# A change to a kernel

A Trainium2 kernel in Tile. Each change is traced through the code before it is run; then its result is given, and at the end why.

## The inputs

From the reference program:

~~~python
D_MODEL = 1024
BATCH = 1
SEQ = 1024
DEPTH = 1
GRID_W = 64
HEAD_DIM = 64
N_Q_HEADS = 8
N_KV_HEADS = 2
GQA_GROUP = N_Q_HEADS // N_KV_HEADS
ATTN_WIDTH = N_Q_HEADS * HEAD_DIM
KV_WIDTH = N_KV_HEADS * HEAD_DIM
Q_BLOCK = 128
AXIAL_DIM = HEAD_DIM // 2
ROPE_THETA = 10000.0
CHUNK = 128
N_GROUPS = 8
GMLP_WIDTH = 512
GROUP_DIM = GMLP_WIDTH // N_GROUPS
N_BRANCHES = 2
EPS = 1e-6
IN_SIZES = (ATTN_WIDTH, KV_WIDTH, KV_WIDTH, ATTN_WIDTH,
            GMLP_WIDTH, GMLP_WIDTH, GMLP_WIDTH, N_BRANCHES * D_MODEL)
IN_WIDTH = sum(IN_SIZES)
IN_SPLITS = tuple(int(s) for s in np.cumsum(IN_SIZES)[:-1])
kernel_name = "hybrid_gqa_axialrope_gmlp_gated_merge"
_drawn_inputs = setup_inputs
def setup_inputs(seed: int = 0) -> dict:
    key = jax.random.key(seed)
    ks = jax.random.split(key, 16)
    L = DEPTH
    nrm = lambda k, shape, fan: jax.random.normal(k, shape, jnp.float32) * (fan ** -0.5)
    return {
        "x": jax.random.normal(ks[0], (BATCH, SEQ, D_MODEL), jnp.float32),
        "norm_gain": 1.0 + 0.05 * jax.random.normal(ks[1], (L, D_MODEL), jnp.float32),
        "w_in": nrm(ks[2], (L, D_MODEL, IN_WIDTH), D_MODEL),
        "q_gain": 1.0 + 0.05 * jax.random.normal(ks[3], (L, HEAD_DIM), jnp.float32),
        "k_gain": 1.0 + 0.05 * jax.random.normal(ks[4], (L, HEAD_DIM), jnp.float32),
        "w_proj_attn": nrm(ks[5], (L, ATTN_WIDTH, D_MODEL), ATTN_WIDTH),
        "ln_v_gain": 1.0 + 0.05 * jax.random.normal(ks[6], (L, GMLP_WIDTH), jnp.float32),
        "ln_v_bias": 0.02 * jax.random.normal(ks[7], (L, GMLP_WIDTH), jnp.float32),
        "w_spatial": nrm(ks[8], (L, N_GROUPS, CHUNK, CHUNK), CHUNK),
        "b_spatial": 1.0 + 0.05 * jax.random.normal(ks[9], (L, N_GROUPS, CHUNK), jnp.float32),
        "w_proj_gmlp": nrm(ks[10], (L, GMLP_WIDTH, D_MODEL), GMLP_WIDTH),
        "b_merge": 0.02 * jax.random.normal(ks[11], (L, N_BRANCHES, D_MODEL), jnp.float32),
        "w_out": nrm(ks[12], (L, D_MODEL, D_MODEL), D_MODEL),
        "final_gain": 1.0 + 0.05 * jax.random.normal(ks[13], (D_MODEL,), jnp.float32),
    }
def setup_inputs(seed=0):
    import zlib
    import numpy as np
    out = dict(_drawn_inputs(seed))
    spreads = {}
    factors = {'q_gain': 8.0,
     'k_gain': 8.0,
     'w_proj_attn': 3.203,
     'ln_v_gain': 5.473,
     'ln_v_bias': 29.435,
     'b_spatial': 5.721,
     'b_merge': 8.0}
    for name, (base, spread) in spreads.items():
        noise = np.random.default_rng([zlib.crc32(name.encode()), seed]).standard_normal(out[name].shape)
        drawn = base * np.exp(spread * noise) if base else spread * noise
        out[name] = __import__('jax').numpy.asarray(drawn.astype(out[name].dtype))
    for name, factor in factors.items():
        out[name] = (out[name] * factor).astype(out[name].dtype)
    return out
~~~

## The kernel

This version passes the check below. Parts that the changes do not touch are left out, as marked.

~~~python
import math
from contextlib import ExitStack
import concourse.bass as bass
import concourse.tile as tile
from concourse import mybir
from concourse.masks import make_identity
from concourse._compat import with_exitstack
F32 = mybir.dt.float32
F32R = mybir.dt.float32r
F16 = mybir.dt.float16
AF = mybir.ActivationFunctionType
ALU = mybir.AluOpType
AX = mybir.AxisListType
P = 128
NT = 8
D = 1024
# ... lines 17 to 20 left out
W_VIN, W_Q, W_KV, W_TR, W_PROJ, W_OUT = 0, 4, 8, 10, 38, 46
C_GAIN, C_BM, C_LNG, C_LNB, C_BSP, C_QG, C_QGS, C_KG, C_KGS, C_COS, C_SIN, C_END = (
    0, 8, 24, 28, 32, 544, 608, 672, 736, 800, 1312, 1824)
@with_exitstack
def hybrid_block_kernel(
# ... lines 26 to 28 left out
    xT: bass.AP,
    wall: bass.AP,
    cst: bass.AP,
    fgr: bass.AP,
    wsp: bass.AP,
    out: bass.AP,
):
    nc = tc.nc
    act, dve, pool, pe = nc.scalar, nc.vector, nc.gpsimd, nc.tensor
    sb = ctx.enter_context(tc.tile_pool(name="sb", bufs=1))
    ps = ctx.enter_context(tc.tile_pool(name="ps", bufs=1, space=bass.MemoryType.PSUM))
# ... lines 40 to 52 stand in the diff
        return sb.tile([P, n], F32, tag=f"sm{n}", bufs=8 if n == 1 else 3, name=name)
    def const(shape, name, dt=F32):
        return sb.tile(shape, dt, tag=name, bufs=1, name=name)
    def ps_s(name):
        return ps.tile([P, 1024], F32, tag="S", bufs=3, name=name)
    def ps_o(name):
        return ps.tile([P, 512], F32, tag="o", bufs=1, name=name)
    def ps_z(name):
        return ps.tile([P, 512], F32, tag="z", bufs=1, name=name)
    def ps_oz(i, name):
        return (ps_z if i % 2 else ps_o)(name)
    def H(h):
        return slice(512 * h, 512 * h + 512)
    def C(c):
        return slice(128 * c, 128 * c + 128)
    def heads(ap):
        return ap.rearrange("p (h d) -> p h d", d=64)
    mhalf = const([P, 16], "mhalf")
# ... lines 71 to 75 left out
    cs = const([P, C_BSP], "cs")
    gain = cs[:, C_GAIN:C_GAIN + 8]
    ident = t2("ident")[:, 0:P]
    make_identity(nc, ident)
    identr = const([P, P], "identr", F32R)
    dve.tensor_copy(identr, ident)
    ones = t2("ones")[:, 0:P]
# ... lines 83 to 90 left out
    def split(hi, lo, raw, eng, eng_lo=dve):
        hi_part(eng, hi, raw)
        eng_lo.tensor_tensor(out=lo, in0=raw, in1=hi if hi.dtype == F16 else hi.bitcast(F32), op=ALU.subtract)
    def load_w(i, half, tag="wraw", bufs=4):
        raw = sb.tile([P, 512], F32, tag=tag, bufs=bufs, name=f"wraw{i}{half}")
        nc.sync.dma_start(out=raw, in_=wall[i, :, H(half)])
        return raw
    def stream_w(i, half, eng=pool, eng_lo=dve):
        raw = load_w(i, half)
        hi = sb.tile([P, 512], F32R, tag="wh", bufs=3, name=f"wh{i}{half}")
        lo = sb.tile([P, 512], F32R, tag="wl", bufs=3, name=f"wl{i}{half}")
        split(hi, lo, raw, eng, eng_lo)
        return hi, lo
    def power_rstd(dst, ssq, n, inv):
        dve.tensor_scalar(out=dst, in0=ssq, scalar1=inv, scalar2=EPS, op0=ALU.mult, op1=ALU.add)
        pool.tensor_tensor(out=dst, in0=dst, in1=mhalf[:, 0:n], op=ALU.pow)
# ... lines 107 to 119 stand in the diff
            if dt == 0 and i == 0:
                nc.scalar.dma_start(out=cs, in_=cst[:, 0:C_BSP])
            if dt == 0 and i != 1:
                first_w(i // 2)
        for r in cuts:
# ... lines 125 to 164 stand in the diff
        for j in range(2):
            dt = 2 * i + j
            if dt == 0:
# ... lines 168 to 174 stand in the diff
            elif j == 0:
                wh, wl = stream_w(W_KV + i // 2, i % 2, act)
# ... lines 177 to 198 stand in the diff
        src = kvb[b].rearrange("p (t e) -> p t e", e=256)
# ... lines 200 to 206 stand in the diff
        pt = ps_oz(len(nscale), f"us{name}")
        for i in range(n):
            pe.matmul(pt[:, 0:1], mscale.broadcast_to([P, P]), ss[:, i:i + 1], start=(i == 0), stop=(i == n - 1))
        sc = sb.tile([P, 2], F32, tag=tag, bufs=bufs, name=f"sc{name}")
        act.copy(sc[:, 1:2], pt[:, 0:1])
        pool.tensor_scalar(out=sc[:, 1:2], in0=sc[:, 1:2], scalar1=1.0, scalar2=1e-30, op0=ALU.mult, op1=ALU.add)
        pool.tensor_tensor(out=sc[:, 0:1], in0=sc[:, 1:2], in1=mhalf[:, 0:1], op=ALU.pow)
        pool.tensor_tensor(out=sc[:, 1:2], in0=sc[:, 1:2], in1=sc[:, 0:1], op=ALU.mult)
        pool.tensor_scalar(out=sc[:, 1:2], in0=sc[:, 1:2], scalar1=gsc[:, 1:2], scalar2=1.0, op0=ALU.mult, op1=ALU.mult)
        return sc
# ... lines 217 to 300 stand in the diff
        act.activation(t, t, AF.Tanh, scale=2.0 * GELU_C * 0.044715)
        dve.scalar_tensor_tensor(out=t, in0=t, scalar=1.0, in1=w, op0=ALU.add, op1=ALU.mult)
    def v_post(c, g):
        st = small(f"st{c}", 6)
        dve.bn_stats(st, g)
        mv = small(f"mv{c}", 2)
        dve.bn_aggr(mv, st)
        rs = small(f"rs{c}")
        power_rstd(rs, mv[:, 1:2], 1, 1.0)
        dve.tensor_scalar(out=g, in0=g, scalar1=mv[:, 0:1], scalar2=rs, op0=ALU.subtract, op1=ALU.mult)
        vh = sb.tile([P, 512], F32R, tag="wh", bufs=3, name=f"vh{c}")
        vl = sb.tile([P, 512], F32R, tag="wl", bufs=3, name=f"vl{c}")
        split(vh, vl, g, act)
        return vh, vl
    def spatial(c, vhl):
        vh, vl = vhl
        pt = ps_s(f"sp{c}")
# ... lines 318 to 321 left out
        for g2 in range(2):
            rows = slice(64 * g2, 64 * g2 + 64)
# ... lines 324 to 352 left out
    def q_post(g, qst):
# ... lines 354 to 357 left out
        for k in range(2):
            tt = 2 * g + k
            qs = t4("og", f"qs{tt}", F32R).rearrange("p (h d) -> p h d", d=128)
            act.copy(qs[:, :, 0:64], q4[:, k])
            dve.tensor_tensor(out=qs[:, :, 64:128], in0=q4[:, k], in1=qs[:, :, 0:64].bitcast(F32), op=ALU.subtract)
            full = ps_s(f"qtp{tt}") if QTP[g] == "s" else None
            for hh in range(2):
                if full is not None:
                    pt = full[:, H(hh)]
                else:
                    pt = {"o": ps_o, "z": ps_z, "S": ps_s}[QTP[g][hh]](f"qtp{tt}{hh}")
                for h in range(4):
                    pe.transpose(pt[:, C(h)].bitcast(F32R), qs[:, 4 * hh + h, :], identr)
                for i in range(2):
# ... lines 372 to 388 stand in the diff
    tabq = [tq[:, H(i)] for i in range(2)]
    nc.sync.dma_start(out=rtk[:, 0, :], in_=cst[:, C_COS:C_END])
    gq = t2("gq")
    nc.sync.dma_start(out=gq[:, 0:256], in_=cst[:, C_QG:C_QG + 256])
    dve.tensor_scalar(out=gq[:, 0:128], in0=gq[:, 0:128], scalar1=0.125, scalar2=None, op0=ALU.mult)
    for tab, o in (((rtk[:, 1, H(0)], rtk[:, 1, H(1)]), 128), (tabq, 0)):
        for half in range(2):
            dve.tensor_tensor(
                out=heads(tab[half]), in0=heads(rtk[:, 0, H(half)]),
                in1=gq[:, None, o + 64 * half:o + 64 * half + 64].broadcast_to([P, 8, 64]),
# ... lines 399 to 412 stand in the diff
    vab, dgv, vinv = (vscr[:, C(i)] for i in range(3))
    e2 = vscr[:, 384:448]
    dve.tensor_reduce(out=vab, in_=vn.rearrange("p (t e) -> p e t", e=128), axis=AX.X, op=ALU.max,
                      apply_absolute_value=True)
    vmx = small("vmx")
    pt = ps_o("vabT")
    pe.transpose(pt[:, 0:P], vab, identr.bitcast(F32))
    dve.tensor_reduce(out=vmx, in_=pt[:, 0:P], axis=AX.X, op=ALU.max)
    dve.tensor_scalar(out=vmx, in0=vmx, scalar1=1e-30, scalar2=None, op0=ALU.max)
    dve.tensor_scalar(out=dgv, in0=identr.bitcast(F32), scalar1=vmx, scalar2=None, op0=ALU.mult)
    pt = ps_z("vmxB")
    pe.matmul(pt[:, 0:P], ones, dgv, start=True, stop=True)
    dve.reciprocal(vinv, pt[:, 0:P])
    dve.tensor_tensor(out=e2, in0=identr[:, 0:64].bitcast(F32), in1=identr[:, 64:128].bitcast(F32), op=ALU.add)
    dve.tensor_tensor(out=vab.rearrange("p (v d) -> p v d", v=2), in0=pt[:, 0:P].rearrange("p (v d) -> p v d", v=2),
                      in1=e2[:, None, :].broadcast_to([P, 2, 64]), op=ALU.mult)
    vsc = const([P, 2], "vsc")
    dve.tensor_reduce(out=vsc, in_=vab.rearrange("p (v d) -> p v d", v=2), axis=AX.X, op=ALU.add)
    dve.tensor_scalar(out=vsc, in0=vsc, scalar1=1.0 / (PSCALE * VSCALE), scalar2=None, op0=ALU.mult)
    dve.tensor_tensor(out=v3, in0=v3, in1=vinv[:, None, :].broadcast_to([P, 8, 128]), op=ALU.mult)
    v4 = vn.rearrange("p (t h d) -> p t h d", h=2, d=64)
    act.activation(vS[:, :, :, 0:64], v4, AF.Copy, scale=VSCALE)
    dve.scalar_tensor_tensor(out=vS[:, :, :, 64:128], in0=v4, scalar=VSCALE, in1=vS[:, :, :, 0:64],
# ... lines 436 to 450 stand in the diff
        pt = ps_oz(t2k, f"ktp{t2k}")
        for s in range(2):
            for k in range(2):
                pe.transpose(pt[:, C(2 * s + k)].bitcast(F32R), khl[s][:, C(2 * t2k + k)], identr)
# ... lines 455 to 461 stand in the diff
                else:
                    act.copy(dst, src)
    qsts = {}
    def q_group(g):
        sp = ps_s(f"q{g}")
# ... lines 467 to 474 stand in the diff
    def all_scales():
        n = len(order)
        ss = const([P, n, 2], "wss")
        for i, o in enumerate(order):
            for h in range(2):
                raw = load_w(W_TR + base[o[0]] + int(o[1]), h)
                act.activation(raw, raw, AF.Square, accum_out=ss[:, i, h:h + 1])
        s1 = const([P, n], "wsum")
        dve.tensor_reduce(out=s1, in_=ss, axis=AX.X, op=ALU.add)
        pt = ps_o("wus")
        pe.matmul(pt[:, 0:n], mscale.broadcast_to([P, P]), s1, start=True, stop=True)
        s0 = const([P, n], "wsc0")
        dve.tensor_scalar(out=s1, in0=pt[:, 0:n], scalar1=1.0, scalar2=1e-30, op0=ALU.mult, op1=ALU.add)
        pool.tensor_tensor(out=s0, in0=s1, in1=mhalf[:, 0:n], op=ALU.pow)
        dve.tensor_tensor(out=s1, in0=s1, in1=s0, op=ALU.mult)
        dve.tensor_scalar(out=s1, in0=s1, scalar1=gsc[:, 1:2], scalar2=None, op0=ALU.mult)
        for i, o in enumerate(order):
            wsc[o] = s0[:, i:i + 1], s1[:, i:i + 1]
# ... lines 493 to 527 stand in the diff
                                 in1=bterm[:, t:t + 1, :].broadcast_to([P, 8, 128]),
                                 op0=ALU.mult, op1=ALU.add)
    def z_mm(o, ws, h):
        for dt in range(8):
            wh, wl = (ws[:, dt // 4, k, C(dt % 4)] for k in range(2))
            pe.matmul(o, wh, x16[dt][:, 0, H(h)], start=(dt == 0), stop=False)
            pe.matmul(o, wh, x16[dt][:, 1, H(h)], start=False, stop=False)
            pe.matmul(o, wl, x16[dt][:, 0, H(h)], start=False, stop=(dt == 7))
    def silu2(zp, sc, name):
        t = t2(f"{name}t")
        act.activation(t, zp, AF.Tanh, scale=sc)
        dve.scalar_tensor_tensor(out=t, in0=t, scalar=1.0, in1=zp, op0=ALU.add, op1=ALU.mult)
# ... lines 540 to 545 left out
    def fill_u(et, h, ws):
        zp = fill_bank(f"u{et}{h}")
        ws, sc = ws
# ... lines 549 to 556 left out
        ws, bsc[et] = ws
# ... lines 558 to 560 left out
    og, gat, bsc = {}, {}, {}
    def fill_a(et, h, ws):
        zp = fill_bank(f"ga{et}{h}")
        ws, sc = ws
# ... lines 565 to 574 left out
    avs = const([P, 4], "avs")
    T16 = {}
    WENG = (act, pool)
    GSP = (act, act)
    GLO = (dve, dve, dve, dve)
    PTAG = ("T16", "P", "P")
    QTAG = ("T16", "p16", "p16")
    LATE = (1, 5)
    PMIN, QMIN = 12, 12
    def scores(j, qt, h):
        sp = ps_s(f"s{j}{qt}{h}")
# ... lines 586 to 593 stand in the diff
        Pt = t4(PTAG[n % len(PTAG)] if n >= PMIN else "P", f"P{j}{qt}{h}")
        rsum = small(f"rsum{j}{qt}{h}")
        act.activation(Pt, sp, AF.Exp, bias=nm, accum_out=rsum)
        ri = small(f"ri{j}{qt}{h}")
        act.mul(ri, rsum, 1.0 / PSCALE)
        dve.reciprocal(ri, ri)
        p16 = t4(QTAG[n % len(QTAG)] if n >= QMIN else "p16", f"p16{j}{qt}{h}", F16, (P, 2048))
        hi, lo = p16[:, 0:1024], p16[:, 1024:2048]
        act.activation(hi, Pt, AF.Copy, scale=ri)
        dve.scalar_tensor_tensor(out=lo, in0=Pt, scalar=ri, in1=hi, op0=ALU.mult, op1=ALU.subtract)
        if h == 0:
            T16[j, qt] = sb.tile([P, 2, 16, 128], F16, tag="ptr", bufs=2, name=f"T{j}{qt}")
        nc.sync.dma_start_transpose(T16[j, qt][:, h], p16)
    def mix(j, qt):
        v = j // 2
        ot = ps_o(f"o{j}{qt}")
        T = T16[j, qt]
# ... lines 611 to 623 left out
    for i, (k, et, h) in enumerate(halves[ramp:]):
# ... lines 625 to 634 left out
    for i, f in enumerate(halves[:ramp]):
        run_fill(*f)
        if f[2]:
            prep_next()
        if i in late:
            q_post(late[i], qsts[late[i]])
    for n in range(32):
        if ramp + n in late:
            q_post(late[ramp + n], qsts[late[ramp + n]])
        for m in (2 * n + ahead, 2 * n + ahead + 1):
            if m < 64:
                scores(*hs[m])
        mix(*hs[2 * n][:2])
        for f in plan.get(n, []):
# ... lines 649 to 661 stand in the diff
    def proj_b(dt):
        yp = ps_s(f"yb{dt}")
# ... lines 664 to 670 stand in the diff
        def put(key, raw):
            i = count[0]
            count[0] += 1
            hi, lo = alloc(key, i)
            split(hi, lo, raw, e_hi[i % len(e_hi)], e_lo[i % len(e_lo)])
            for j in range(n):
                B.setdefault(key, []).append((hi[:, j, :], lo[:, j, :]))
        def sub(i, dst, u, v):
            e_sub[i].tensor_tensor(out=dst, in0=u, in1=v, op=ALU.subtract)
# ... lines 680 to 690 left out
    def seven(name, n, w, B, c, weights):
        def product(key, raw):
            hi, lo = weights(key, raw)
# ... lines 694 to 697 left out
        def add(dst, bank, other):
# ... lines 699 to 705 left out
        add(c[1][0], product("T3", a21), c[0][1])
        o = product("T1", s1)
        add(c[1][1], o, c[1][0])
        add(c[0][1], o, c[0][1])
        add(c[0][1], product("22", s2), c[0][1])
        yield
        add(c[1][0], product("T4", a22), c[1][0])
        yield
    def sums(a11, a12, a21, a22, s1, s2):
        dve.tensor_tensor(out=s1, in0=a21, in1=a22, op=ALU.add)
        dve.tensor_tensor(out=s2, in0=s1, in1=a11, op=ALU.subtract)
# ... lines 717 to 728 stand in the diff
    ALO = (dve, dve)
    XSUB = (dve, dve, dve, dve)
    XHI = (act, act)
    XLO = (dve, dve)
# ... lines 733 to 750 stand in the diff
        for r in range(2):
            dt = j + 4 * r
            for h in range(2):
                t = q[r, h] = xraw[dt][:, None, H(h)]
                dve.scalar_tensor_tensor(out=xraw[dt][:, H(h)], in0=xraw[dt][:, H(h)], scalar=gs[:, dt:dt + 1],
                                         in1=rB[:, H(h)], op0=ALU.mult, op1=ALU.mult)
        if j == 0:
            room = [x16[k][:, :, H(1)] for k in range(4)]
        elif j == 1:
            room = [t4("og", f"xf{j}{k}", F16, (P, 2048)).rearrange("p (n f t) -> p n f t", n=2, f=2) for k in range(2)]
            room = [t[:, n] for t in room for n in range(2)]
        else:
            t = sb.tile([P, 4, 2, 512], F16, tag="ptr", bufs=2, name=f"xf{j}")
# ... lines 764 to 780 left out
        for key, dt, h in (("11", j, 0), ("22", j + 4, 1), ("21", j + 4, 0)):
# ... lines 782 to 799 left out
            t = sb.tile([P, 2, 256], F32R, tag="wh", bufs=WHB, name=f"wp{b}{i}{key}")
# ... lines 801 to 805 left out
    def pair_weights(dt):
        t = t8("qT", 4, f"graw{dt}", F32)
        nc.sync.dma_start(out=t[:, 0, :], in_=wall[W_TR + 20 + dt])
        nc.sync.dma_start(out=t[:, 1, :], in_=wall[W_TR + 12 + dt])
        a21, a22, a11, a12 = (t[:, k, H(h)] for k in range(2) for h in range(2))
        ss = small(f"gss{dt}", 4)
        for i, t in enumerate((a21, a22, a11, a12)):
            act.activation(junk(f"gsq{dt}{i}"), t, AF.Square, accum_out=ss[:, i:i + 1])
        sc = unit_scale(ss, 4, f"g{dt}")
        return sums(a11, a12, a21, a22, t2(f"s1{dt}"), t2(f"s2{dt}")), sc
    def pair(dt, w, sc):
        def weights(key, raw):
# ... lines 818 to 854 stand in the diff
            hi, lo = t[:, 0, :], t[:, 1, :]
        elif dt < 6:
            t = t8("ptr", 2, f"yhl{dt}")
            hi, lo = t[:, 0, :], t[:, 1, :]
        else:
            hi, lo = (t4("T16", f"y{k}{dt}", F32R) for k in "hl")
        act.activation(hi, ys[dt], AF.Copy, scale=0.5)
        dve.scalar_tensor_tensor(out=lo, in0=ys[dt], scalar=0.5, in1=hi.bitcast(F32), op0=ALU.mult, op1=ALU.subtract)
        yhl[dt] = hi, lo
# ... lines 864 to 866 left out
    for step in MORDER.split():
# ... lines 868 to 877 left out
        elif step[0] == "g":
            gates[i] = pair(i, *pws.pop(i))
            try_merge(i)
        elif step[0] == "a":
            t = t8("qT", 4, f"ya{i}", F32)
            for k in range(2):
                yas[2 * i + k] = t[:, k, :]
            proj_pair(i, 0, GA, [yas[2 * i], yas[2 * i + 1]])
            for k in range(2):
                try_merge(2 * i + k)
# ... lines 888 to 894 stand in the diff
        dve.scalar_tensor_tensor(out=xn, in0=xn, scalar=rs, in1=fg, op0=ALU.mult, op1=ALU.mult)
        nc.sync.dma_start(out=out[C(tt), :], in_=xn)
    def finish_last(tt, h, o, ss):
        xn, y = xr[tt], sqy[:, 1, :]
        dve.tensor_tensor(out=xn[:, H(h)], in0=o, in1=xn[:, H(h)], op=ALU.add)
        act.activation(sqy[:, 0, H(h)], xn[:, H(h)], AF.Square, accum_out=ss[:, h:h + 1])
        if h == 0:
            dve.tensor_scalar(out=ss[:, 2:3], in0=ss[:, 0:1], scalar1=1.0 / D, scalar2=EPS, op0=ALU.mult, op1=ALU.add)
        else:
            dve.scalar_tensor_tensor(out=ss[:, 2:3], in0=ss[:, 1:2], scalar=1.0 / D, in1=ss[:, 2:3],
                                     op0=ALU.mult, op1=ALU.add)
# ... lines 906 to 908 left out
        pool.tensor_tensor(out=ss[:, 3:4], in0=ss[:, 2:3], in1=mhalf[:, 0:1], op=ALU.pow)
        act.activation(y[:, H(0)], y[:, H(0)], AF.Copy, scale=ss[:, 3:4])
        nc.scalar.dma_start(out=out[C(tt), H(0)], in_=y[:, H(0)])
        dve.tensor_scalar(out=y[:, H(1)], in0=y[:, H(1)], scalar1=ss[:, 3:4], scalar2=None, op0=ALU.mult)
        nc.sync.dma_start(out=out[C(tt), H(1)], in_=y[:, H(1)])
    for dt in range(EARLY, 8):
        out_weight(dt)
        split_y(dt)
    xr = [t4(tag, f"xr{i}") for i, tag in enumerate("P P p16 p16 rB".split())]
    xr4 = sb.tile([P, 4, 1024], F32, tag="vm", bufs=1, name="xr4")
# ... lines 919 to 925 stand in the diff
    def out_mm(sp, tt, dt, h):
        (yh, yl), (ph, pl) = yhl[dt], who[dt]
        mm3(sp, yh[:, C(tt)], yl[:, C(tt)], ph[:, H(h)], pl[:, H(h)], dt == 0, dt == 7)
    FIRST = 3
    sps = [ps_s(f"out{tt}") for tt in range(FIRST)]
    for dt in range(8):
        for tt in range(FIRST):
            for h in range(2):
                out_mm(sps[tt][:, H(h)], tt, dt, h)
    for tt in range(FIRST, 7):
        sps.append(ps_s(f"out{tt}"))
# ... lines 937 to 943 left out
    for tt in range(7):
# ... lines 945 to 948 left out
def _layout(a):
# ... lines 950 to 960 left out
    wall = np.concatenate([nat(slice(1792, 2304), 2), nat(slice(0, 512), 2), nat(slice(512, 768), 4),
# ... lines 962 to 975 left out
    cst = np.concatenate([
# ... lines 977 to 979 left out
    wsp = a["w_spatial"][0].transpose(2, 0, 1).reshape(128, 1024)
# ... lines 981 to 983 left out
def kernel(**inputs):
# ... lines 985 to 992 left out
    for name, a in zip(_NAMES, _layout(ins)):
        arrays[f"in_{name}_dram"] = a
        args.append(nc.dram_tensor(f"in_{name}_dram", a.shape, _mybir.dt.from_np(a.dtype), kind="ExternalInput").ap())
    args.append(nc.dram_tensor("out_0_dram", (1024, 1024), _mybir.dt.float32, kind="ExternalOutput").ap())
# ... lines 997 to 1000 left out
~~~

## The check

Each version is built for the chip and then run in the instruction-level simulator with its race detector on. The run must end, and the outputs must be finite and agree with the reference within bounds. A version can fail by a data race, a semaphore race, a deadlock, NaN or inf, wrong values, a read of memory that it has not written, or a refusal by the build. The simulator fills memory that was never written with NaN and refuses most reads of bytes that still belong to an earlier tile. Tile gives a tile its slot at its first write; tiles of one tag take their slots in the order in which the code first writes them, while other ready work may be reordered; a deadlock over slots is found when the kernel is built.

## Change 1, to the kernel above

~~~diff
--- before.py
+++ after.py
@@ -40,13 +40,17 @@
     NWARM = 10
     NWE = (act, act)
     NWL = (dve, dve)
-    BUFS = {"xr": 10, "F": 3, "G": 3, "T16": 4, "vS": 1, "P": 2, "p16": 2, "og": 2, "rB": 1, "gg": 6}
+    BUFS = {"xa": 4, "T16": 4, "vS": 1, "P": 2, "p16": 2, "og": 2, "rB": 1, "gg": 6}
     def t4(tag, name, dt=F32, shape=(P, 1024)):
         return sb.tile(list(shape), dt, tag=tag, bufs=BUFS[tag], name=name)
     def t2(name, dt=F32):
         return sb.tile([P, 512], dt, tag="t2", bufs=4, name=name)
     def t8(tag, bufs, name, dt=F32R):
         return sb.tile([P, 2, 1024], dt, tag=tag, bufs=bufs, name=name)
+    def tX(name, dt=F32R):
+        return t8("X", 8, name, dt)
+    def tX16(name):
+        return sb.tile([P, 2, 2, 1024], F16, tag="X", bufs=8, name=name)
     def junk(name):
         return ps_o(name)
     def small(name, n=1):
@@ -107,13 +111,13 @@
     warmp = ps_z("warmp")
     for i in range(NWARM):
         pe.matmul(warmp[:, 0:P], ones, ones, start=True, stop=True)
-    xraw0 = []
+    xh, xl = [], []
     def first_w(j):
         nc.sync.dma_start(out=wr[:, 256 * j:256 * j + 256], in_=wall[W_KV, :, 256 * j:256 * j + 256])
     def load_x(dt):
-        raw = t4("xr", f"xraw{dt}")
-        hi = t4("F", f"xh{dt}", F32R)
-        lo = t4("G", f"xl{dt}", F32R)
+        raw = t4("T16", f"xraw{dt}")
+        t = tX(f"xhl{dt}")
+        hi, lo = t[:, 0, :], t[:, 1, :]
         cuts = [slice(0, 256), slice(256, 512), H(1)] if dt == 0 else [H(0), H(1)] if dt < 3 else [slice(0, 1024)]
         for i, r in enumerate(cuts):
             nc.sync.dma_start(out=raw[:, r], in_=xT[C(dt), r])
@@ -125,40 +129,17 @@
             act.activation(hi[:, r], raw[:, r], AF.Copy, scale=gain[:, dt:dt + 1])
             dve.scalar_tensor_tensor(out=lo[:, r], in0=raw[:, r], scalar=gain[:, dt:dt + 1], in1=hi[:, r].bitcast(F32),
                                      op0=ALU.mult, op1=ALU.subtract)
-        xraw0.append(raw)
-        return hi, lo
-    ssq = []
-    def add_square(dt):
-        t = t4("T16", f"xsq{dt}")
-        act.activation(t, xraw0[dt], AF.Square)
-        if dt in SQNEW:
-            ssq.append(t)
-        else:
-            dve.tensor_tensor(out=ssq[-1], in0=ssq[-1], in1=t, op=ALU.add)
-        if dt + 1 in SQNEW or dt == 7:
-            for tt in range(NT):
-                with tc.high_priority():
-                    pe.matmul(sst[:, tt:tt + 1], ssq[-1][:, C(tt)], ones[:, 0:1], start=(len(ssq) == 1 and tt == 0),
-                              stop=(dt == 7 and tt == NT - 1))
-    SQNEW = (0, 3, 6)
+        xh.append(hi)
+        xl.append(lo)
+    ssx = const([P, NT], "ssx")
+    def add_square(tt):
+        xn = t4("og", f"xn{tt}")
+        nc.sync.dma_start(out=xn, in_=x[C(tt), :])
+        act.activation(xn, xn, AF.Square, accum_out=ssx[:, tt:tt + 1])
     def mm3(o, ah, al, bh, bl, start, stop):
         pe.matmul(o, ah, bh, start=start, stop=False)
         pe.matmul(o, ah, bl, start=False, stop=False)
         pe.matmul(o, al, bh, start=False, stop=stop)
-    sst = ps_o("sst")
-    def gain_scale():
-        gsq = small("gsq")
-        act.activation(gs, gain, AF.Square, accum_out=gsq)
-        ssp = ps_z("ssx")
-        pe.matmul(ssp[:, 16:17], ones, gsq, start=True, stop=True)
-        dve.tensor_scalar(out=gsc[:, 0:1], in0=ssp[:, 16:17], scalar1=2.0 ** -16, scalar2=1e-30, op0=ALU.mult, op1=ALU.add)
-        pool.tensor_tensor(out=gsc[:, 0:1], in0=gsc[:, 0:1], in1=mhalf[:, 0:1], op=ALU.pow)
-        dve.reciprocal(gsc[:, 1:2], gsc[:, 0:1])
-        dve.tensor_scalar(out=gs, in0=gain, scalar1=gsc[:, 0:1], scalar2=None, op0=ALU.mult)
-        dve.tensor_scalar(out=bmh, in0=cs[:, C_BM:C_BM + 16], scalar1=0.5, scalar2=None, op0=ALU.mult)
-    gs = const([P, NT], "gs")
-    gsc = const([P, 2], "gsc")
-    bmh = const([P, 16], "bmh")
     kvs = [ps_s(f"kv{b}") for b in range(2)]
     kvb = [s[:, H(h)] for s in kvs for h in range(2)]
     for i in range(4):
@@ -168,7 +149,7 @@
                 wh = sb.tile([P, 512], F32R, tag="wh", bufs=3, name="whk0")
                 wl = sb.tile([P, 512], F32R, tag="wl", bufs=3, name="wlk0")
                 wr = sb.tile([P, 512], F32, tag="wraw", bufs=4, name="wrawk0")
-            xhi, xlo = load_x(dt)
+            load_x(dt)
             if i == 0:
                 r = slice(256 * j, 256 * j + 256)
                 split(wh[:, r], wl[:, r], wr[:, r], act)
@@ -177,22 +158,8 @@
             r = slice(256 * j, 256 * j + 256)
             for tt in range(NT):
                 o = kvb[tt // 2][:, 256 * (tt % 2):256 * (tt % 2) + 256]
-                mm3(o, xhi[:, C(tt)], xlo[:, C(tt)], wh[:, r], wl[:, r],
+                mm3(o, xh[dt][:, C(tt)], xl[dt][:, C(tt)], wh[:, r], wl[:, r],
                     dt == 0 and tt % 2 == 0, dt == 7 and tt % 2 == 1)
-            add_square(dt)
-            if dt == 3:
-                gain_scale()
-    rstd = const([P, NT], "rstd")
-    rstdh = const([P, NT], "rstdh")
-    rsq = const([P, NT], "rsq")
-    rB = t4("rB", "rB")
-    with tc.high_priority():
-        power_rstd(rstd, sst[:, 0:NT], NT, 1.0 / D)
-        dve.tensor_scalar(out=rstdh, in0=rstd, scalar1=0.5, scalar2=None, op0=ALU.mult)
-        rp = ps_s("rb")
-        for tt in range(NT):
-            pe.matmul(rp[:, C(tt)], rstdh[:, tt:tt + 1].broadcast_to([P, P]), identr.bitcast(F32), start=True, stop=True)
-        act.copy(rB, rp)
     kn = t4("T16", "kn")
     vn = t4("T16", "vn")
     for b in range(4):
@@ -200,7 +167,54 @@
         r = slice(256 * b, 256 * b + 256)
         act.copy(kn[:, r].rearrange("p (t e) -> p t e", e=128), src[:, :, 0:128])
         dve.tensor_copy(vn[:, r].rearrange("p (t e) -> p t e", e=128), src[:, :, 128:256])
+    def nat_weights(first, dts, between=None):
+        ws = []
+        for dt in dts:
+            raw = load_w(first + dt // 2, dt % 2)
+            if dt % 2 == 0:
+                hi = t4("P" if dt < 4 else "p16", f"nh{first}{dt}", F32R)
+            if dt % 4 == 0:
+                lo = t8("ptr", 2, f"nl{first}{dt}")
+            l = lo[:, dt % 4 // 2, H(dt % 2)]
+            split(hi[:, H(dt % 2)], l, raw, NWE[dt % 2], NWL[dt % 2])
+            ws.append((hi[:, H(dt % 2)], l))
+            if between is not None:
+                between(dt)
+        return ws
+    def nat_group(name, g, ws):
+        sp = ps_s(f"{name}{g}")
+        for dt in range(8):
+            for k in range(2):
+                c = C(2 * g + k)
+                mm3(sp[:, H(k)], xh[dt][:, c], xl[dt][:, c], ws[dt][0], ws[dt][1], dt == 0, dt == 7)
+        return sp
+    wv = nat_weights(W_VIN, range(8), add_square)
+    ssp = ps_z("ssx")
+    gsq = small("gsq")
+    gs = const([P, NT], "gs")
+    act.activation(gs, gain, AF.Square, accum_out=gsq)
+    pe.matmul(ssp[:, 16:17], ones, gsq, start=True, stop=True)
+    gsc = const([P, 2], "gsc")
+    dve.tensor_scalar(out=gsc[:, 0:1], in0=ssp[:, 16:17], scalar1=2.0 ** -16, scalar2=1e-30, op0=ALU.mult, op1=ALU.add)
+    pool.tensor_tensor(out=gsc[:, 0:1], in0=gsc[:, 0:1], in1=mhalf[:, 0:1], op=ALU.pow)
+    dve.reciprocal(gsc[:, 1:2], gsc[:, 0:1])
+    dve.tensor_scalar(out=gs, in0=gain, scalar1=gsc[:, 0:1], scalar2=None, op0=ALU.mult)
+    rstd = const([P, NT], "rstd")
+    power_rstd(rstd, ssx, NT, 1.0 / D)
+    bmh = const([P, 16], "bmh")
+    dve.tensor_scalar(out=bmh, in0=cs[:, C_BM:C_BM + 16], scalar1=0.5, scalar2=None, op0=ALU.mult)
+    rstdh = const([P, NT], "rstdh")
+    dve.tensor_scalar(out=rstdh, in0=rstd, scalar1=0.5, scalar2=None, op0=ALU.mult)
+    rsq = const([P, NT], "rsq")
     dve.tensor_tensor(out=rsq, in0=rstd, in1=rstd, op=ALU.mult)
+    rB = t4("rB", "rB")
+    with tc.high_priority():
+        rp = [ps_z("rb0"), ps_o("rb1")]
+        for tt in range(NT):
+            pe.matmul(rp[tt // 4][:, C(tt % 4)], rstdh[:, tt:tt + 1].broadcast_to([P, P]), identr.bitcast(F32),
+                      start=True, stop=True)
+        for h in range(2):
+            act.copy(rB[:, H(h)], rp[h])
     nscale = []
     def unit_scale(ss, n, name, tag="sc", bufs=3):
         nscale.append(name)
@@ -217,84 +231,35 @@
     def split16(hi, lo, raw, sc, how):
         act.activation(hi, raw, AF.Copy, scale=sc)
         dve.scalar_tensor_tensor(out=lo, in0=raw, scalar=sc, in1=hi, op0=ALU.mult, op1=ALU.subtract)
-    def nat_load(first, raws, name):
+    def nat_scale(first, name):
         ss = small(f"ss{name}", 8)
         for dt in range(8):
-            nc.sync.dma_start(out=raws[dt], in_=wall[first + dt // 2, :, H(dt % 2)])
-        return ss
-    def nat_scale(raws, ss, dst, name):
-        for dt in range(8):
-            act.activation(dst[dt][:, 0, :], raws[dt], AF.Square, accum_out=ss[:, dt:dt + 1])
+            raw = load_w(first + dt // 2, dt % 2)
+            act.activation(raw, raw, AF.Square, accum_out=ss[:, dt:dt + 1])
         dve.tensor_reduce(out=ss[:, 0:1], in_=ss, axis=AX.X, op=ALU.add)
+        nscale.clear()
         return unit_scale(ss, 1, name)
-    def nat_split(dt, raws, dst, sc):
-        split16(dst[dt][:, 0, :], dst[dt][:, 1, :], raws[dt], sc[:, 0:1], "dve")
-        return dst[dt][:, 0, :], dst[dt][:, 1, :]
-    x16 = []
-    def norm_all():
-        def raw_part(dt):
-            dve.scalar_tensor_tensor(out=xraw0[dt], in0=xraw0[dt], scalar=gs[:, dt:dt + 1], in1=rB, op0=ALU.mult, op1=ALU.mult)
-        raw_part(0)
-        for dt in range(8):
-            if dt < 7:
-                raw_part(dt + 1)
-            t = sb.tile([P, 2, 1024], F16, tag="xr", bufs=BUFS["xr"], name=f"x16{dt}")
-            act.copy(t[:, 0, :], xraw0[dt])
-            dve.tensor_tensor(out=t[:, 1, :], in0=xraw0[dt], in1=t[:, 0, :], op=ALU.subtract)
-            x16.append(t)
+    x16, xpair = {}, {}
+    def load_pair(k):
+        xpair[k] = t8("qT", 4, f"xp{k}", F32)
+        for i in range(2):
+            nc.sync.dma_start(out=xpair[k][:, i, :], in_=xT[C(2 * k + i), :])
+    def norm_part(dt):
+        raw = xpair[dt // 2][:, dt % 2, :]
+        dve.scalar_tensor_tensor(out=raw, in0=raw, scalar=gs[:, dt:dt + 1], in1=rB, op0=ALU.mult, op1=ALU.mult)
+    def norm_split(dt):
+        raw = xpair[dt // 2][:, dt % 2, :]
+        if dt < 4:
+            t = sb.tile([P, 2, 1024], F16, tag="xa", bufs=BUFS["xa"], name=f"x16{dt}")
+        else:
+            if dt % 2 == 0:
+                x16["t"] = tX16(f"x16{dt}")
+            t = x16["t"][:, dt % 2]
+        act.copy(t[:, 0, :], raw)
+        dve.tensor_tensor(out=t[:, 1, :], in0=raw, in1=t[:, 0, :], op=ALU.subtract)
+        x16[dt] = t
     def nat_part(o, dt, tt, w):
         mm3(o, x16[dt][:, 0, C(tt)], x16[dt][:, 1, C(tt)], w[0], w[1], dt == 0, dt == 7)
-    def quads(tags, name, dt):
-        r = []
-        for i, tag in enumerate(tags):
-            if tag == "ptr":
-                t = sb.tile([P, 8, 512], dt, tag="ptr", bufs=2, name=f"{name}{i}") if dt == F16 else \
-                    sb.tile([P, 4, 512], dt, tag="ptr", bufs=2, name=f"{name}{i}")
-            elif tag == "kT":
-                t = sb.tile([P, 8, 512], dt, tag="kT", bufs=1, name=f"{name}{i}")
-            else:
-                t = t4(tag, f"{name}{i}", dt, (P, 2048)).rearrange("p (n t) -> p n t", t=512)
-            if dt == F16:
-                r += [t[:, 2 * k:2 * k + 2, :] for k in range(t.shape[1] // 2)]
-            else:
-                r += [t[:, k, :] for k in range(t.shape[1])]
-        return r
-    rv = quads(("ptr", "ptr"), "rawv", F32)
-    wv16 = quads(("P", "P", "p16", "p16"), "wv16", F16)
-    ssv = nat_load(W_VIN, rv, "v")
-    scv = nat_scale(rv, ssv, wv16, "v")
-    scv2 = small("scv2")
-    dve.tensor_scalar(out=scv2, in0=scv[:, 1:2], scalar1=2.0, scalar2=None, op0=ALU.mult)
-    vsp = [ps_s(f"v{g}") for g in range(3)]
-    with tc.high_priority(), tc.manual_schedule(engines={dve.engine, act.engine}):
-        norm_all()
-    wv = [nat_split(dt, rv, wv16, scv) for dt in range(8)]
-    for dt in range(6):
-        for c in range(6):
-            nat_part(vsp[c // 2][:, H(c % 2)], dt, c, wv[dt])
-    for c in range(6):
-        for dt in (6, 7):
-            nat_part(vsp[c // 2][:, H(c % 2)], dt, c, wv[dt])
-    wsh = t4("og", "wsh", F32R)
-    wsl = t4("og", "wsl", F32R)
-    wsr = []
-    for h in range(2):
-        raw = sb.tile([P, 512], F32, tag="wraw", bufs=4, name=f"wspr{h}")
-        wsr.append(raw)
-        nc.sync.dma_start(out=raw, in_=wsp[:, H(h)])
-        split(wsh[:, H(h)], wsl[:, H(h)], raw, act)
-    bsp = t2("bsp")
-    nc.sync.dma_start(out=bsp, in_=cst[:, C_BSP:C_BSP + 512])
-    bterm = sb.tile([P, 4, 128], F32, tag="wraw", bufs=4, name="bterm")
-    for h in range(2):
-        pt = ps_o(f"wsum{h}")
-        pe.matmul(pt, ones, wsr[h], start=True, stop=True)
-        for t in (2 * h, 2 * h + 1):
-            for g2 in range(2):
-                rows = slice(64 * g2, 64 * g2 + 64)
-                dve.scalar_tensor_tensor(
-                    out=bterm[rows, t, :], in0=pt[rows, C(2 * (t % 2) + g2)], scalar=cs[rows, C_LNB + t:C_LNB + t + 1],
-                    in1=bsp[rows, C(t)], op0=ALU.mult, op1=ALU.add)
     def gelu_of_half(w, t):
         act.activation(t, w, AF.Square, scale=2.0)
         dve.scalar_tensor_tensor(out=t, in0=t, scalar=1.0 / 0.044715, in1=w, op0=ALU.add, op1=ALU.mult)
@@ -372,17 +337,71 @@
                     act.copy(qT[2 * hh + i][:, :, C(tt)],
                              pt[:, 256 * i:256 * i + 256].rearrange("p (h t) -> p h t", t=128))
     QTP = ("oz", "oo", "s", "s")
-    QTMP = ("P", "p16", "T16", "T16")
+    QTMP = ("p16", "p16", "T16", "T16")
+    QST = ("P", "P", "T16", "T16")
     vm = sb.tile([P, 4, 1024], F32, tag="vm", bufs=1, name="vm")
     vst = {}
-    def v_gelu(c, src):
-        if c % 4 == 0:
-            vst["t"] = t8("qT", 4, f"vst{c}", F32)
-        vst[c] = vst["t"][:, c % 4 // 2, H(c % 2)]
-        act.activation(vst[c], src, AF.Gelu_apprx_tanh, scale=scv2)
+    def v_group(g):
+        sp = nat_group("v", g, wv)
+        for k in range(2):
+            c = 2 * g + k
+            if c % 4 == 0:
+                vst["t"] = t8("qT", 4, f"vst{c}", F32)
+            vst[c] = vst["t"][:, c % 4 // 2, H(c % 2)]
+            act.activation(vst[c], sp[:, H(k)], AF.Gelu_apprx_tanh, scale=rstd[:, c:c + 1])
     def v_finish(g):
         for c in (2 * g, 2 * g + 1):
             spatial(c, v_post(c, vst[c]))
+    wsh = t4("og", "wsh", F32R)
+    wsl = t4("og", "wsl", F32R)
+    wsr = []
+    for h in range(2):
+        raw = sb.tile([P, 512], F32, tag="wraw", bufs=4, name=f"wspr{h}")
+        wsr.append(raw)
+        nc.sync.dma_start(out=raw, in_=wsp[:, H(h)])
+        split(wsh[:, H(h)], wsl[:, H(h)], raw, act)
+    bsp = t2("bsp")
+    nc.sync.dma_start(out=bsp, in_=cst[:, C_BSP:C_BSP + 512])
+    bterm = sb.tile([P, 4, 128], F32, tag="wraw", bufs=4, name="bterm")
+    for h in range(2):
+        pt = ps_o(f"wsum{h}")
+        pe.matmul(pt, ones, wsr[h], start=True, stop=True)
+        for t in (2 * h, 2 * h + 1):
+            for g2 in range(2):
+                rows = slice(64 * g2, 64 * g2 + 64)
+                dve.scalar_tensor_tensor(
+                    out=bterm[rows, t, :], in0=pt[rows, C(2 * (t % 2) + g2)], scalar=cs[rows, C_LNB + t:C_LNB + t + 1],
+                    in1=bsp[rows, C(t)], op0=ALU.mult, op1=ALU.add)
+    v_group(0)
+    for k in range(3):
+        load_pair(k)
+    v_group(1)
+    for dt in range(4):
+        norm_part(dt)
+        norm_split(dt)
+    load_pair(3)
+    v_group(2)
+    norm_part(4)
+    norm_part(5)
+    with tc.high_priority():
+        scq = nat_scale(W_Q, "q")
+    qc = const([P, 2], "qc")
+    dve.tensor_scalar(out=qc[:, 1:2], in0=scq[:, 1:2], scalar1=2.0, scalar2=None, op0=ALU.mult)
+    dve.tensor_scalar(out=qc[:, 0:1], in0=qc[:, 1:2], scalar1=qc[:, 1:2], scalar2=1.0 / 64, op0=ALU.mult, op1=ALU.mult)
+    v_finish(0)
+    v_group(3)
+    norm_part(6)
+    norm_part(7)
+    for dt in range(4, 8):
+        norm_split(dt)
+    wq = []
+    for dt in range(8):
+        if dt % 4 == 0:
+            wqt = sb.tile([P, 4, 2, 512], F16, tag="ptr", bufs=2, name=f"wq{dt}")
+        raw = load_w(W_Q + dt // 2, dt % 2)
+        wq.append((wqt[:, dt % 4, 0, :], wqt[:, dt % 4, 1, :]))
+        split16(*wq[dt], raw, scq[:, 0:1], "dve")
+    v_finish(1)
     ktmp = t4("T16", "ktmp")
     rtk = t8("qT", 4, "rtk", F32)
     tq = t4("T16", "tabq")
@@ -399,14 +418,8 @@
                 op=ALU.mult)
     Aq, Bq = (heads(t) for t in tabq)
     Ak, Bk = (heads(rtk[:, 1, H(i)]) for i in range(2))
-    rq = quads(("kT",), "rawq", F32)
-    wq16 = quads(("ptr", "ptr"), "wq16", F16)
-    ssqw = nat_load(W_Q, rq, "q")
-    scq = nat_scale(rq, ssqw, wq16, "q")
-    qc = const([P, 2], "qc")
-    dve.tensor_scalar(out=qc[:, 1:2], in0=scq[:, 1:2], scalar1=2.0, scalar2=None, op0=ALU.mult)
-    dve.tensor_scalar(out=qc[:, 0:1], in0=qc[:, 1:2], scalar1=qc[:, 1:2], scalar2=1.0 / 64, op0=ALU.mult, op1=ALU.mult)
     vS = sb.tile([P, 8, 2, 128], F16, tag="vS", bufs=1, name="vS")
+    kT = [tX(f"kT{v}") for v in range(2)]
     v3 = vn.rearrange("p (t e) -> p t e", e=128)
     dve.tensor_tensor(out=v3, in0=v3, in1=rstd[:, :, None].broadcast_to([P, 8, 128]), op=ALU.mult)
     vscr = t2("vscr")
@@ -436,15 +449,6 @@
                              op0=ALU.mult, op1=ALU.subtract)
     head_norm(kn, ktmp, 0, 8, "kf")
     rope(kn, ktmp, Ak, Bk, 8, 2)
-    for c in range(6):
-        v_gelu(c, vsp[c // 2][:, H(c % 2)])
-    sp = ps_s("v3")
-    for c in (6, 7):
-        for dt in range(8):
-            nat_part(sp[:, H(c % 2)], dt, c, wv[dt])
-        v_gelu(c, sp[:, H(c % 2)])
-    wq = [nat_split(dt, rq, wq16, scq) for dt in range(8)]
-    kT = sb.tile([P, 4, 1024], F32R, tag="kT", bufs=1, name="kT")
     khl = [t4("T16", f"k{i}", F32R) for i in ("hi", "lo")]
     split(khl[0], khl[1], kn, act)
     for t2k in range(4):
@@ -455,7 +459,7 @@
         p3 = pt.rearrange("p (s k) -> p s k", s=2)
         for v in range(2):
             for half in range(2):
-                dst = kT[64 * half:64 * half + 64, 2 * v:2 * v + 2, 256 * t2k:256 * t2k + 256]
+                dst = kT[v][64 * half:64 * half + 64, :, 256 * t2k:256 * t2k + 256]
                 src = p3[64 * v:64 * v + 64]
                 if half == v:
                     dve.tensor_copy(dst, src)
@@ -467,8 +471,10 @@
         for dt in range(8):
             for k in range(2):
                 nat_part(sp[:, H(k)], dt, 2 * g + k, wq[dt])
-        qsts[g] = t4("T16", f"qst{g}")
+        qsts[g] = t4(QST[g], f"qst{g}")
         act.copy(qsts[g], sp)
+    q_group(0)
+    q_group(1)
     order = ["u2", "a0", "u0", "b1", "u1", "u3", "a1", "b0", "b2", "b3", "a2", "a3"]
     ws = {}
     base = {"a": 0, "u": 4, "b": 8}
@@ -493,35 +499,33 @@
     wsc = {}
     def prep(k, et):
         name = f"{k}{et}"
-        t = sb.tile([P, 2, 2, 512], F16, tag=WT[0], bufs=BUFS[WT.pop(0)], name=f"w{name}")
+        if not wt:
+            w = sb.tile([P, 2, 2, 2, 512], F16, tag="X", bufs=8, name=f"w{name}")
+            wt.extend(w[:, k] for k in range(2))
+        t = wt.pop(0)
         sc = wsc[name]
         for i in range(2):
             raw = load_w(W_TR + base[k] + et, i)
             split16(t[:, i, 0, :], t[:, i, 1, :], raw, sc[0], "dve")
         ws[k, et] = t, sc[1]
-    WT = "F G F G F G xr xr F G F G".split()
+    wt = []
     todo = list(order)
     def prep_next(n=1):
         for _ in range(n):
             if todo:
                 o = todo.pop(0)
                 prep(o[0], int(o[1]))
-    v_finish(0)
     all_scales()
-    v_finish(1)
-    q_group(0)
     v_finish(2)
-    prep_next()
-    q_group(1)
-    v_finish(3)
-    prep_next()
     qT = [t8("qT", 4, f"qT{j}") for j in range(4)]
     q_post(0, qsts[0])
+    q_group(2)
     prep_next()
-    q_group(2)
+    v_finish(3)
     q_post(1, qsts[1])
     prep_next()
     q_group(3)
+    prep_next(2)
     for t in range(4):
         m3 = vm[:, t, :].rearrange("p (c i) -> p c i", i=128)
         dve.scalar_tensor_tensor(out=m3, in0=m3, scalar=cs[:, C_LNG + t:C_LNG + t + 1],
@@ -586,8 +590,8 @@
         v = j // 2
         qs = qT[j][:, h, C(qt)]
         for hf in range(2):
-            pe.matmul(sp[:, H(hf)], qs, kT[:, 2 * v, H(hf)], start=True, stop=False)
-            pe.matmul(sp[:, H(hf)], qs, kT[:, 2 * v + 1, H(hf)], start=False, stop=True)
+            pe.matmul(sp[:, H(hf)], qs, kT[v][:, 0, H(hf)], start=True, stop=False)
+            pe.matmul(sp[:, H(hf)], qs, kT[v][:, 1, H(hf)], start=False, stop=True)
         nm = small(f"nm{j}{qt}{h}")
         dve.tensor_reduce(out=nm, in_=sp, axis=AX.X, op=ALU.max, negate=True)
         n = 16 * j + 2 * qt + h
@@ -649,13 +653,14 @@
             run_fill(*f)
             if f[2]:
                 prep_next()
-    gmh = sb.tile([P, 4, 1024], F32R, tag="kT", bufs=1, name="gmh")
-    gml = []
+    gmh, gml = [], []
     for et in range(4):
-        gml.append(t4(("xr", "xr", "F", "G")[et], f"gml{et}", F32R))
+        t = tX(f"gm{et}")
+        gmh.append(t[:, 0, :])
+        gml.append(t[:, 1, :])
         sc = bsc[et]
-        act.activation(gmh[:, et, :], vm[:, et, :], AF.Copy, scale=sc)
-        dve.scalar_tensor_tensor(out=gml[et], in0=vm[:, et, :], scalar=sc, in1=gmh[:, et, :].bitcast(F32),
+        act.activation(gmh[et], vm[:, et, :], AF.Copy, scale=sc)
+        dve.scalar_tensor_tensor(out=gml[et], in0=vm[:, et, :], scalar=sc, in1=gmh[et].bitcast(F32),
                                  op0=ALU.mult, op1=ALU.subtract)
     y_hi = sb.tile([P, 4, 1024], F32, tag="vm", bufs=1, name="y47")
     ys = [t4(("P", "p16")[dt // 2], f"y{dt}") if dt < 4 else y_hi[:, dt - 4, :] for dt in range(8)]
@@ -664,7 +669,7 @@
         hi, lo = stream_w(W_PROJ + dt, 1, act, dve)
         for h in range(2):
             for et in range(4):
-                mm3(yp[:, H(h)], hi[:, C(et)], lo[:, C(et)], gmh[:, et, H(h)], gml[et][:, H(h)], et == 0, et == 3)
+                mm3(yp[:, H(h)], hi[:, C(et)], lo[:, C(et)], gmh[et][:, H(h)], gml[et][:, H(h)], et == 0, et == 3)
         act.copy(ys[dt], yp)
     def make_forms(q, n, alloc, B, e_sub, e_hi, e_lo):
         count = [0]
@@ -717,12 +722,11 @@
         dve.tensor_tensor(out=a21, in0=a11, in1=a21, op=ALU.subtract)
         return a11, a12, a21, a22, s1, s2
     GPW = "dve"
-    GGTAGS = "G G G rB"
-    GAT = ("F F", "F xr", "T16 T16", "T16 T16", "kT", "kT", "xr vS")
+    GAT = ("X", "X", "T16 T16", "T16 T16", "X", "X", "rB vS")
     W16B = 4
     WHB = 3
     YB = 2
-    XT = ("G", "T16", "T16", "T16")
+    XT = ("X", "T16", "T16", "T16")
     WPL = (dve, dve)
     ASUB = (dve, dve, dve, dve)
     AHI = (act, act)
@@ -733,18 +737,16 @@
     XCS = (0, 1, 3, 5)
     EARLY = 2
     MORDER = "w0 g0 w1 g1 w2 A a0 g2 w3 g3 w4 a1 g4 w5 g5 w6 a2 g6 w7 a3 o g7"
-    gk = []
     def g_tile(key, i):
-        if GAT[i] == "kT":
-            if not gk:
-                t = sb.tile([P, 4, 2, 512], F32R, tag="kT", bufs=1, name="gk")
-                gk.extend(t[:, k] for k in range(4))
-            return gk.pop(0), gk.pop(0)
+        if GAT[i] == "X":
+            t = tX(f"gf{key}").rearrange("p k (j t) -> p k j t", j=2)
+            return t[:, 0], t[:, 1]
         return [t4(GAT[i].split()[p], f"gf{key}{p}", F32R).rearrange("p (j t) -> p j t", j=2) for p in range(2)]
     XB, xraw = {}, {}
     def load_chunk(j):
+        t = tX(f"xraw{j}", F32) if XT[j] == "X" else None
         for dt in (j, j + 4):
-            xraw[dt] = t4(XT[j], f"xraw{dt}")
+            xraw[dt] = t4(XT[j], f"xraw{dt}") if t is None else t[:, dt // 4, :]
             nc.sync.dma_start(out=xraw[dt], in_=xT[C(dt), :])
     def x_chunk(j):
         q = {}
@@ -818,37 +820,38 @@
             t = sb.tile([P, 2, 512], F16, tag="wl", bufs=3, name=f"wg{dt}{key}")
             split16(t[:, 0], t[:, 1], raw, sc[:, 0:1], GPW)
             return t[:, 0], t[:, 1]
-        ga, gb = (t4(GGT.pop(0), f"g{k}{dt}") for k in "ab")
+        t = tX(f"gg{dt}", F32)
+        ga, gb = t[:, 0, :], t[:, 1, :]
         it = seven(f"g{dt}", 4, w, XB, [halves_of(ga), halves_of(gb)], weights)
         next(it)
         act.activation(ga, ga, AF.Tanh, bias=bmh[:, dt:dt + 1], scale=sc[:, 1:2])
         next(it)
         act.activation(gb, gb, AF.Tanh, bias=bmh[:, 8 + dt:9 + dt], scale=sc[:, 1:2])
         return ga, gb
-    GGT = GGTAGS.split() * 16
     def merge(dt, ga, gb, ya):
         dve.scalar_tensor_tensor(out=ga, in0=ga, scalar=1.0, in1=ya, op0=ALU.add, op1=ALU.mult)
         dve.scalar_tensor_tensor(out=ys[dt], in0=gb, scalar=1.0, in1=ys[dt], op0=ALU.add, op1=ALU.mult)
         dve.tensor_tensor(out=ys[dt], in0=ys[dt], in1=ga, op=ALU.add)
     gates, GA, pws, yas = {}, {}, {}, {}
     yhl, who = {}, []
-    wor, who4 = [], []
+    wor = []
     def load_out():
         for dt in range(8):
-            raw = t4("F F F xr T16 T16 T16 T16".split()[dt], f"wor{dt}")
+            if dt < 4 and dt % 2 == 0:
+                t = tX(f"wor{dt}", F32)
+            raw = t[:, dt % 2, :] if dt < 4 else t4("T16", f"wor{dt}")
             nc.sync.dma_start(out=raw, in_=wall[W_OUT + dt])
             wor.append(raw)
     def out_weight(dt):
-        if dt == 0:
-            who4.append(sb.tile([P, 4, 1024], F32R, tag="kT", bufs=1, name="who"))
-        if dt < 2:
-            hi, lo = who4[0][:, 2 * dt, :], who4[0][:, 2 * dt + 1, :]
+        if WOT[dt] == "X":
+            t = tX(f"wo{dt}")
+            hi, lo = t[:, 0, :], t[:, 1, :]
         else:
-            hi, lo = (t4(t, f"wo{dt}{k}", F32R) for k, t in enumerate(WOT[dt - 2].split()))
+            hi, lo = (t4(t, f"wo{dt}{k}", F32R) for k, t in enumerate(WOT[dt].split()))
         act.copy(hi, wor[dt])
         dve.tensor_tensor(out=lo, in0=wor[dt], in1=hi.bitcast(F32), op=ALU.subtract)
         who.append((hi, lo))
-    WOT = ("xr vS", "xr xr", "xr xr", "og og", "xr xr", "xr xr")
+    WOT = ("X", "X", "X", "xa xa", "xa xa", "og og", "X", "X")
     def split_y(dt):
         if dt < 4:
             t = t8("qT", 4, f"yhl{dt}")
@@ -888,7 +891,7 @@
     def finish(tt):
         xn = xr[tt]
         rs = small(f"rs{tt}")
-        sq = t4("G", f"sq{tt}")
+        sq = sqs[tt % 2]
         act.activation(sq, xn, AF.Square, accum_out=rs)
         dve.tensor_scalar(out=rs, in0=rs, scalar1=1.0 / D, scalar2=EPS, op0=ALU.mult, op1=ALU.add)
         pool.tensor_tensor(out=rs, in0=rs, in1=mhalf[:, 0:1], op=ALU.pow)
@@ -919,7 +922,8 @@
     xr += [xr4[:, i, :] for i in range(3)]
     for i in range(8):
         nc.sync.dma_start(out=xr[i], in_=x[C(i), :])
-    fg = t4("G", "fg")
+    fg = t4("rB", "fg")
+    sqs = [t4("T16", f"sq{i}") for i in range(2)]
     nc.sync.dma_start(out=fg, in_=fgr)
     sqy = t8("qT", 4, "sqy", F32)
     sums = small("sums", 4)
~~~

### Trace

1. The hunks, in order.
 - `BUFS`: drops `xr`, `F`, `G`; adds `xa` (4). New `tX`, `tX16`: tag `X`, 8 slots of 8 KiB.
 - `load_x`: raw in `T16`, hi and lo in one `X` tile. `add_square` reads rows of `x` into `og` and sums into `ssx`. `sst` and the early `gain_scale` go.
 - Projection loop: reads `xh[dt]`, `xl[dt]`.
 - New `nat_weights` (`P`, `p16`, `ptr`) and `nat_group` (PSUM `S`); gain scaling and `rB` come later, through banks `z` and `o`.
 - `nat_scale` streams through `wraw`. `load_pair`, `norm_part`, `norm_split` use `qT`, `xa`, `X`.
 - `QTMP`, `QST`, `v_group`, and a new order of v, norm and q work.
 - `kT` becomes two `X` tiles; `q_group` copies to `P` or `T16`.
 - `prep` packs two weights per `X` tile; `q_post(0)` moves ahead of `v_finish(3)`.
 - Tail: `gmh`, `gml`, `GAT`, `XT`, gates, `wor` and `WOT` move to `X`, `xa`, `rB`, `vS`. `sq` moves to two `T16` tiles, `fg` to `rB`.

2. Space. Old: `xr` 10, `F` 3 and `G` 3 at 4 KiB, plus `kT` at 16 KiB: 64 + 16 = 80 KiB. New: `xa` 4 x 4 = 16, `X` 8 x 8 = 64, again 80 KiB. `ssx` adds tens of bytes. No growth that matters.

3. Statistics. `act.activation(xn, xn, AF.Square, accum_out=ssx[:, tt:tt + 1])` sums 1024 columns of token rows, so `ssx[p, tt]` belongs to token 128·tt+p. `power_rstd(rstd, ssx, NT, 1.0 / D)` gives [128, 8]. The trips tt = 0, 4, 7 are called from `between(dt)` in `nat_weights`, so all eight columns exist before that read. The `og` tiles rotate over 2 slots and each dies at its Square. Closed by `wv = nat_weights(W_VIN, range(8), add_square)`.

4. v values. `xh + xl` is raw times gain and the weights are unscaled, so `nat_group` yields x·gain·W with tokens on partitions. `scale=rstd[:, c:c + 1]` completes the normalisation; no factor 2 is needed because `rB`, which holds half of rstd, is not in this path. Each `H(k)` of an `S` tile is its own 2 KiB bank, and each group starts at dt == 0 in it, so no first matmul clears the other's bits, as the Trainium skill describes for the zero region of a bank.

5. The broadcast `rB`. For tt = 0, 4, 7 the destinations are `rp[0][:, C(0)]`, `rp[1][:, C(0)]`, `rp[1][:, C(3)]`. Each is one complete matmul with start and stop, so cleared bits of a neighbour change no data. The two `act.copy(rB[:, H(h)], rp[h])` fill all 1024 columns.

6. Early `X`. Eight `xhl` tiles fill all 8 slots and are last read in `v_group(3)`. Could `norm_split(4)` want a ninth slot too soon? It is written after `v_group(3)` in the code, and that group needs `wv`, `S`, `vst`, the `xhl` tiles and `rstd`. It closes. `x16[4..7]` take two slots, `kT` two, leaving four for packed weights: eight weights live. The ninth weight, `b2`, needs the first tile (`u2`, `a0`) free; seen calls prepare four before the fills and one after each finished pair. The order `halves` is left out, but nothing printed points to a fault.

7. `qT`. First writes: `vst0`, `xp0`, `xp1`, `xp2`, `xp3`, `vst4`, `rtk`, `qT0..3`. `xp3` takes a slot after `norm_split(0)` and `norm_split(1)`; `vst4` takes one after `norm_split(3)`. Fine so far.

8. `q_post(0)` before `v_finish(3)`. `qs0` is tag `og`, whose 2 slots hold `wsh` and `wsl`, presumably read until `spatial(7)`. The qT tiles also need the slot of `vst4`. Is that a cycle? `v_finish(3)` needs `wh`, `wl`, small tiles and `S`; `q2` precedes it in `S`, and its copy goes to `T16`. Nothing printed in that chain reads `qs0` or a qT tile. Other ready work may pass the waiting copy, so this is a delay. Part of `spatial` is left out, so some doubt remains.

9. `kT[v][64 * half:64 * half + 64, :, 256 * t2k:256 * t2k + 256]` is [64, 2, 256], matching `p3[64 * v:64 * v + 64]`. `scores` reads `kT[v][:, 0, ...]` and `[:, 1, ...]`, equal to the old rows 2v and 2v+1. Closed.

10. Tail indices. `WOT` has eight entries for dt 0 to 7. `g_tile` returns two [P, 2, 512] views, the same shapes as before. `wor` uses `X` for dt 0..3, two per tile. Tail demand on `X` starts with four `gm`, one `xraw` and gate tiles, later four `gf`; the calls in between are partly left out.

11. `sqs` in `T16`. `split_y(6)` and `split_y(7)` put four tiles in `T16`, filling its 4 slots until the last `out_mm` with dt 6 and 7. `sq0` then waits for all token tiles. `S` has 3 slots, so `out3` needs `out0` read out. The add into `xr[tt]` is not inside `finish`, which starts from `xn = xr[tt]`; so that read need not wait for `sq`. The calling loop is left out; no certain cycle here.

12. `fg` in `rB`. `BUFS` gives `"rB": 1`. The lines, in code order:
 - `xr = [t4(tag, f"xr{i}") for i, tag in enumerate("P P p16 p16 rB".split())]`: index 4 is tag `rB`.
 - `nc.sync.dma_start(out=xr[i], in_=x[C(i), :])` for i = 0..7: the first write of `xr[4]` takes the single slot.
 - `fg = t4("rB", "fg")`, then its load, `nc.sync.dma_start(out=fg, in_=fgr)`: the next first write on the same tag.
 
 Does `xr[4]` die before that load? It holds the residual row block 4, and `finish(4)` does `dve.scalar_tensor_tensor(out=xn, in0=xn, scalar=rs, in1=fg, ...)` with `xn = xr[4]`, then stores `xn` to `out`. So the last access of `xr[4]` comes after a read of `fg`.

13. The cycle. `fg` gets its slot only when `xr[4]` is released. `xr[4]` is released after the multiply by `fg` and its store. That multiply needs the load of `fg`. Could reordering put `fg` first? Tiles of one tag are first written in code order, and the loop over `xr` stands before the `fg` load. Could another slot serve? `rB` has one. Before the change `fg` sat in `G`, with three slots, so the cycle is new. The earlier `rB` tiles (the broadcast and the `GAT` entry `"rB vS"`) do not help: they only precede `xr[4]`.

14. Weighing. The cycle in step 13 holds on every schedule and needs no unseen line beyond the call of `finish` for block 4. Steps 8 and 11 are delays at most on what is printed. No printed line gives a wrong value or an unwritten read before it. The forecast is a deadlock over the single `rB` slot, between `xr[4]` and `fg`, found when the kernel is built.

Verdict before the run: it deadlocks (chance of passing: 4 in 100).

### Result

The version deadlocked.

~~~text
DeadlockException: Deadlock detected!
Tile fg_7228 (needed by I-7231, InstDMACopy from kernel.py::927) is waiting for a slot of tag 'rB' of pool 'sb' (bufs=1); all of that tag's slots are held by xr4_7218.
If the tiles on a line above must be live at the same time, raise bufs= for their tag or give some of them another tag.
  line 1001, in kernel: with _tile.TileContext(nc, schedule_with_timeline_sim=True) as tc:
~~~

## Trying a fix

Steps 12 and 13 found this: `fg_7228`, needed by DMA `I-7231`, waits for the one `rB` slot held by `xr4_7218`. `fg` needs a 4 KiB slot outside that cycle; `vS` fits, since the new `WOT` no longer uses it and its last printed tenant is the `GAT` form.

~~~diff
--- before.py
+++ after.py
@@ -923,5 +923,5 @@
     for i in range(8):
         nc.sync.dma_start(out=xr[i], in_=x[C(i), :])
-    fg = t4("rB", "fg")
+    fg = t4("vS", "fg")
     sqs = [t4("T16", f"sq{i}") for i in range(2)]
     nc.sync.dma_start(out=fg, in_=fgr)
~~~

`fg` follows the `GAT` form in `vS`, whose reads end with the `a` steps and need no `fg`; `xr[4]` keeps `rB` alone. Both tiles take 4 KiB, so space is unchanged. What remains is the wait of `sq0` in `T16` for the halves of `y6` and `y7`, likely only a delay, and wrong values or races that a run past the build could still show. Chance of passing: 82 in 100.

The patched version passed the check.

The pass confirms that `fg` in `vS` breaks the cycle and that `sqs` can stay in `T16`; the patched version was not run on a chip. The patch cures the fault and keeps the change. It ties the `fg` load to the end of the `GAT` tile in `vS`; that this tile's reads end with the `a` steps rests on left-out lines. `X`, with eight slots, is another place to try.

## Why change 1 failed

The deciding rule is the check's: a tile gets its slot at its first write, and tiles of one tag take slots in code order, so a one-slot tag cannot hold two tiles of which the earlier needs the later before its own last access. Before the change `fg` sat in `G`, which had three slots, apart from `rB`.

On a chip. The build stops while the instructions are being ordered, so no program exists and nothing reaches a chip.

The trace in hindsight. The trace reached the real cause; steps 12 and 13 decided it and hold. Steps 6, 8, 10 and 11 rested partly on left-out lines: `halves`, part of `spatial`, the tail calls and the loop around `finish`. The patched version keeps all those tile placements, `sqs` in `T16` included, and passes, so the slot doubts in steps 6, 8, 10 and 11 are settled: none of them is a deadlock.

To carry over. When a tile is moved to another pool tag, list the tiles of that tag that can hold its slots when the new tile is first written. If they fill all the slots, check that at least one of them can reach its last access without the new tile; with one slot, its only holder must.
